# A change to a kernel

A Trainium2 kernel in raw Bass. Each change is traced through the code before it is run; then its result is given, and at the end why.

## The inputs

From the reference program:

~~~python
D_MODEL = 1024
BATCH = 1
SEQ = 256
DEPTH = 2
N_MIXERS = 2
HEAD_DIM = 64
N_Q_HEADS = D_MODEL // HEAD_DIM
N_KV_HEADS = N_Q_HEADS // 4
GQA_GROUP = N_Q_HEADS // N_KV_HEADS
WINDOW = 128
BLOCK = 128
ROT_DIM = HEAD_DIM // 4
ROPE_THETA = 500000.0
LRU_WIDTH = D_MODEL
LRU_BLOCKS = 4
LRU_BLOCK_W = LRU_WIDTH // LRU_BLOCKS
CONV_WIDTH = 4
CONV_LEFT = 2
LRU_C = 8.0
N_EXPERTS = 16
EXPERT_FF = D_MODEL
CAPACITY_FACTOR = 2
LN_EPS = 1e-5
ALPHA = (2 * DEPTH) ** 0.25
BETA = (8 * DEPTH) ** -0.25
N_ATTN_LAYERS = (DEPTH + 1) // 2
N_LRU_LAYERS = DEPTH // 2
GRID_W = 64
CTX_LEN = 256
DEEPNORM_ALPHA = (2 * DEPTH) ** 0.25
DEEPNORM_BETA = (8 * DEPTH) ** -0.25
LN_EPS_2 = 1e-6
N_EVEN = (DEPTH + 1) // 2
N_ODD = DEPTH // 2
GLA_HEADS = 4
GLA_DK = 64
GLA_DV = 128
GLA_QK_W = GLA_HEADS * GLA_DK
GLA_V_W = GLA_HEADS * GLA_DV
GLA_GATE_RANK = 16
GLA_TAU = 16.0
GLA_CHUNK = 64
MLA_HEADS = 8
MLA_NOPE = 64
MLA_ROPE = 32
MLA_V = 64
MLA_Q_RANK = 256
MLA_KV_RANK = 128
Q_BLOCK = 128
def setup_inputs(seed=0):
    out = dict(first_inputs(seed))
    for name, value in second_inputs(seed + 1).items():
        if name != "x":
            out[name + "_2"] = value
    return out
def setup_inputs(seed=0):
    import zlib
    import numpy as np
    out = dict(_drawn_inputs(seed))
    spreads = {}
    factors = {'attn_sink': 8.0,
     'lru_b_rgate': 8.0,
     'lru_b_igate': 8.0,
     'ctx_2': 3.227,
     'ada_b_2': 4.372,
     'gla_b_2': 7.516,
     'gla_norm_g_2': 8.0,
     'mla_q_norm_g_2': 8.0,
     'mla_w_uq_2': 3.756,
     'mla_kv_norm_g_2': 8.0,
     'sgu_b_2': 4.807}
    for name, (base, spread) in spreads.items():
        noise = np.random.default_rng([zlib.crc32(name.encode()), seed]).standard_normal(out[name].shape)
        drawn = base * np.exp(spread * noise) if base else spread * noise
        out[name] = __import__('jax').numpy.asarray(drawn.astype(out[name].dtype))
    for name, factor in factors.items():
        out[name] = (out[name] * factor).astype(out[name].dtype)
    return out
~~~

## The kernel

This version passes the check below. Parts that the changes do not touch are left out, as marked.

~~~python
from contextlib import ExitStack
import numpy as np
import concourse.bass as bass
from concourse import mybir
F32 = mybir.dt.float32
U32 = mybir.dt.uint32
F32R = mybir.dt.float32r
ACT = mybir.ActivationFunctionType
ALU = mybir.AluOpType
AX = mybir.AxisListType
P = 128
D = 1024
S = 256
H = S // P
T = D // P
# ... lines 16 to 19 left out
UNIT = 4096
# ... lines 21 to 37 left out
GH, GK, GV, GR, GCH = 4, 64, 128, 16, 64
# ... lines 39 to 50 left out
NG = 4
# ... lines 52 to 63 left out
ODD_W = (("f", 0), ("sv", 1536), ("su", 1024), ("fg", 512), ("sg", 2048))
CTX_W = {18: ("ctx_kv", C_GK, 512), 20: ("ctx_v_lr", C_GV + 256, 256 + 2 * GR), 22: ("ctx_ckr", C_CKV, CKR)}
# ... lines 66 to 105 left out
    def tell(self, name, *events, by=1):
        self.count[name] = self.count.get(name, 0) + by
        for event in events:
            self.value[event] = (self.sem(name), self.count[name])
        return self.sem(name), by
    def after(self, *event):
        if self.counting:
            return self.value.get(event, (None, 0))
        return self.value[event]
    def now(self, name):
        return self.sem(name), self.count[name]
class Counted:
    def then_inc(self, sem, by):
        return self
# ... lines 120 to 129 left out
    def wait_ge(self, sem, value):
        if self.counting or value <= self.passed.get(id(sem), 0):
            return
        self.passed[id(sem)] = value
        self.engine.wait_ge(sem, value)
# ... lines 135 to 144 left out
        self.bn_stats, self.bn_aggr = pick(engine.bn_stats), pick(engine.bn_aggr)
class ScalarEngine(Engine):
    def bind(self, engine, pick):
        self.copy, self.activation = pick(engine.copy), pick(engine.activation)
# ... lines 149 to 151 left out
class Memory:
    def __init__(self, nc):
        self.nc, self.base, self.at = nc, -(-nc.sbuf_base // 32) * 32, 0
        self.size = (nc.sbuf_top - self.base) // 4
    def place(self, name, at, dims, dt=F32):
        n = int(np.prod(dims))
        assert at + n <= self.size, (name, at + n, self.size)
        handle = self.nc.alloc_sbuf_tensor_at(name, [P, *dims], dt, offset=self.base + 4 * at)
        return handle[tuple(slice(None) for _ in range(len(dims) + 1))]
# ... lines 161 to 197 left out
        at = state["at"] % SLOTS
# ... lines 199 to 222 left out
    for i, (name, _) in enumerate(EVEN_W):
# ... lines 224 to 232 left out
    for name, _ in ODD_W:
# ... lines 234 to 238 left out
class Program:
    def __init__(self, nc, sig, buf, dram, out, rows_dram, counting):
        self.nc, self.sig, self.B, self.d, self.out, self.rows_dram = nc, sig, buf, dram, out, rows_dram
        sig.counting, sig.count = counting, {}
# ... lines 243 to 262 left out
        at = {n: slot for n, slot, _ in self.B.units}
# ... lines 264 to 268 left out
        sig, a = self.sig, self.a
        raw, hi = self.plain(name), self.B.slot_r[self.B.place_of[f"{name}_hi"]]
        before = self.B.before_of[f"{name}_hi"]
# ... lines 272 to 277 left out
    def split_weights_vector(self, name, n=UNIT, rounded_here=False):
        sig, v = self.sig, self.v
        raw, hi = self.plain(name), self.B.slot_r[self.B.place_of[f"{name}_hi"]]
        lo = self.B.slot_r[self.B.place_of[name]]
        if name != "qkv2":
            v.wait_ge(*sig.after("arrived", name))
        if rounded_here and self.B.before_of[f"{name}_hi"] is not None:
            v.wait_ge(*sig.after("free", self.B.before_of[f"{name}_hi"]))
        for i in range(4):
            c = slice(i * n // 4, (i + 1) * n // 4)
            if rounded_here:
                v.tensor_copy(hi[:, c], raw[:, c]).then_inc(*sig.tell("weights_rounded_here", ("rounded", name, i)))
            v.wait_ge(*sig.after("rounded", name, i))
            v.tensor_tensor(lo[:, c], raw[:, c], hi[:, c], ALU.subtract).then_inc(*sig.tell("weights_split", ("weights", name, i)))
    def turn_x_tensor(self, stage, banks):
        sig, pe, x = self.sig, self.pe, self.B.x
        for half in range(H):
# ... lines 295 to 302 left out
        sig, a = self.sig, self.a
# ... lines 304 to 307 left out
    def split_x_vector(self, stage, banks, hi, lo):
        sig, v = self.sig, self.v
        for pair in range(T // 2):
            flat = lambda x: x[:, 2 * pair:2 * pair + 2, :].rearrange("p a b -> p (a b)")
# ... lines 312 to 316 left out
        sig, pe = self.sig, self.pe
        for half in range(H):
# ... lines 319 to 330 left out
        sig, a, d = self.sig, self.a, self.d
        _, gain, bias, i = next(s for s in STAGES if s[0] == stage)
# ... lines 333 to 336 left out
        sig, v, B = self.sig, self.v, self.B
# ... lines 338 to 341 left out
        sig, v, B = self.sig, self.v, self.B
# ... lines 343 to 355 left out
        sig, g, B = self.sig, self.g, self.B
# ... lines 357 to 361 left out
        sig, v, x = self.sig, self.v, self.B.x
        for half in range(H):
# ... lines 364 to 371 left out
        sig, sp, d, B = self.sig, self.sp, self.d, self.B
        sp.dma_start(B.ident, d["k_ident"]).then_inc(*sig.tell("ident_loaded", ("ident",), by=16))
        x_rows = d["x"].rearrange("o (h p) d -> p (o h) d", p=P)
        for half in range(H):
            sp.dma_start(B.x[:, half, :], x_rows[:, half, :]).then_inc(*sig.tell(f"x{half}_loaded", ("x", "input", half), by=16))
        for name, slot, before in B.units:
# ... lines 378 to 392 left out
        for half in range(H):
# ... lines 394 to 397 left out
        sig, sp, d, B = self.sig, self.sp, self.d, self.B
        sp.dma_start(B.window, d["k_window"]).then_inc(*sig.tell("window_loaded", ("window",), by=16))
        for dst, key in ((B.gain, "ln_mix_g"), (B.bias, "ln_mix_b")):
            sp.dma_start(dst, d[key][0].partition_broadcast(P)).then_inc(*sig.tell("first_rows", ("rows", "attention"), by=16))
    def unit_parts(self, name, slot):
# ... lines 403 to 421 left out
        if name.startswith("ctx"):
            _, c0, c = next(w for w in CTX_W.values() if w[0] == name)
# ... lines 424 to 440 left out
    def feature_pair(self, stage, name, w, cols, h, bank, width=P):
        sig, pe = self.sig, self.pe
        for k, c in enumerate(cols):
            for t in range(T):
                pe.wait_ge(*sig.after("weights", name, t // 2))
                pe.wait_ge(*sig.after("features", stage, t // 2))
                last = self.product(bank[0:width, k * S:(k + 1) * S], (w[0][:, t, c:c + width], w[1][:, t, c:c + width]),
                                    (h[0][:, t], h[1][:, t]), start=(t == 0), stop=(t == T - 1))
        return last
    def token_half(self, stage, name, w, c, n, h, half, bank):
        sig, pe = self.sig, self.pe
        rows = slice(half * P, (half + 1) * P)
        for t in range(T):
            pe.wait_ge(*sig.after("weights", name, t // 2))
            pe.wait_ge(*sig.after("features", stage, t // 2))
            last = self.product(bank[:, 0:n], (h[0][:, t, rows], h[1][:, t, rows]), (w[0][:, t, c:c + n], w[1][:, t, c:c + n]),
                                start=(t == 0), stop=(t == T - 1))
        return last
# ... lines 459 to 464 left out
        sig, pe, B, K = self.sig, self.pe, self.B, self.B.bank
# ... lines 466 to 497 left out
        for half in range(H):
# ... lines 499 to 557 left out
    def take_qkv(self, c, half):
        psum = self.B.bank[self.QKV_BANKS[c][half]]
        if c < 2:
            dst = self.B.qkv[:, half, c * 768:c * 768 + 512]
# ... lines 562 to 564 left out
        sig, v, B = self.sig, self.v, self.B
# ... lines 566 to 580 left out
        sig, v, B, K = self.sig, self.v, self.B, self.B.bank
# ... lines 582 to 586 left out
        v.tensor_copy(*self.take_qkv(2, 1)).then_inc(*sig.tell("vector_moved", ("qkv_taken", 2, 1)))
# ... lines 588 to 594 left out
        v.tensor_copy(*self.take_qkv(0, 1)).then_inc(*sig.tell("vector_moved", ("qkv_taken", 0, 1)))
        for c, half in ((2, 0), (2, 1), (0, 0), (0, 1)):
# ... lines 597 to 599 left out
        v.tensor_copy(B.columns, K[6][:, 0:96]).then_inc(*sig.tell("vector_moved", ("columns",)))
        v.wait_ge(*sig.after("qT_turned", 0))
        v.tensor_copy(B.qT[:, 0:2, :].rearrange("p a b -> p (a b)"), K[self.QT_BANKS[0]]).then_inc(*sig.tell("vector_moved", ("qT", 0)))
        v.wait_ge(*sig.after("qkv", 1, 1))
        v.tensor_copy(*self.take_qkv(1, 1)).then_inc(*sig.tell("vector_moved", ("qkv_taken", 1, 1)))
# ... lines 605 to 632 left out
                v.tensor_copy(B.qT[:, 4:6, :].rearrange("p a b -> p (a b)"), K[self.QT_BANKS[2]]).then_inc(*sig.tell("vector_moved", ("qT", 2)))
# ... lines 634 to 636 left out
                v.tensor_copy(B.o[:, i // 2, :], K[self.O_BANKS[i // 2 % 2]][:, 0:S]).then_inc(*sig.tell("vector_moved", ("o", i // 2)))
        self.residual_vector("attention", [K[i] for i in self.OUT_BANKS])
    def attention_scalar(self):
        sig, a, B, K, d = self.sig, self.a, self.B, self.B.bank, self.d
        for dst, src in ((B.sink, d["attn_sink"].rearrange("o h -> (o h)").partition_broadcast(P)), (B.rope, d["k_rope"]),
                         (B.slot_no, d["k_slot"]), (B.router, d["moe_w_router"].rearrange("l (p t) e -> p l t e", t=T))):
# ... lines 643 to 680 left out
    def attention_pool(self):
        sig, g, B, d = self.sig, self.g, self.B, self.d
# ... lines 683 to 688 left out
        for name, key, at in COLUMNS:
            a = d[key]
            names = " ".join(["a", "b", "c"][:len(a.shape) - 1])
            flat = a.rearrange(f"{names} (n k) -> ({names} n) k", k=P)
# ... lines 693 to 695 left out
        for half in range(H):
            self.norm_pool("attention", half)
    def modulation_tensor(self, layer, c):
        sig, pe, B = self.sig, self.pe, self.B
        w = self.plain(f"ada{layer}{c}").rearrange("p (t c) -> p t c", t=T)
        bank = B.bank[6 + c // 4][:, c % 4 * P:c % 4 * P + P]
# ... lines 702 to 707 left out
    def modulation_vector(self, layer):
        sig, v, B = self.sig, self.v, self.B
        v.wait_ge(*sig.after("ada_bias", layer))
        for first in (0, 4):
            n = min(4, NA - first)
            v.wait_ge(*sig.after("modulation_summed", layer, first + n - 1))
            for j in range(PACK):
                part = B.ada_rows[32 * j:32 * j + 2, first:first + n, :]
# ... lines 716 to 718 left out
        sig, g, B = self.sig, self.g, self.B
# ... lines 720 to 725 left out
        sig, g, B = self.sig, self.g, self.B
# ... lines 727 to 736 left out
        sig, v, B = self.sig, self.v, self.B
# ... lines 738 to 749 left out
        sig, pe, B = self.sig, self.pe, self.B
        for _ in range(14):
# ... lines 752 to 779 left out
        for half in range(H):
            tokens(f"v0{half}", "ctx_kv", wk, 256, 256, half)
        yield
        for half in range(H):
# ... lines 784 to 791 left out
        for half in range(H):
# ... lines 793 to 823 left out
        sig, v, B = self.sig, self.v, self.B
        for _ in range(6):
# ... lines 826 to 830 left out
        for _ in range(6):
            yield
        v.wait_ge(*sig.after("ctx_loaded"))
        for half in range(H):
# ... lines 835 to 843 left out
        for half in range(H):
# ... lines 845 to 910 left out
    def side_scalar(self):
        sig, a, B = self.sig, self.a, self.B
        for _ in range(14 + 4):
# ... lines 914 to 936 left out
        for dd in range(2):
            for i in range(2):
# ... lines 939 to 942 left out
                part = B.ctx_sums[:, 1:S + 1] if dd == 0 else B.ctx_sums[:, 0:S]
# ... lines 944 to 953 left out
        sig, g, B, d = self.sig, self.g, self.B, self.d
        self.modulation_store_pool(0)
        for _ in range(7):
# ... lines 957 to 960 left out
        for _ in range(7):
# ... lines 962 to 964 left out
        for _ in range(4 + 5):
# ... lines 966 to 970 left out
        sig, a = self.sig, self.a
        for i, part in enumerate(parts):
# ... lines 973 to 976 left out
        sig, v = self.sig, self.v
# ... lines 978 to 980 left out
        sig, g = self.sig, self.g
# ... lines 982 to 984 left out
        sig, v = self.sig, self.v
        self.rms_vector(f"{who}_latent", ss, KVR)
        v.wait_ge(*sig.after("root_mean", f"{who}_latent"))
        for half in range(H):
# ... lines 989 to 991 left out
        sig, pe, B = self.sig, self.pe, self.B
        pe.wait_ge(*sig.after("latents_scaled", who))
        for half in range(H):
# ... lines 995 to 1003 left out
        pe, B = self.pe, self.B
# ... lines 1005 to 1014 left out
        sig, a = self.sig, self.a
# ... lines 1016 to 1023 left out
        sig, v = self.sig, self.v
# ... lines 1025 to 1029 left out
        sig, pe, B, K = self.sig, self.pe, self.B, self.B.bank
# ... lines 1031 to 1036 left out
        for half in range(H):
            pe.wait_ge(*sig.after("x", BEFORE[stage], half))
        for half in range(H):
# ... lines 1040 to 1046 left out
        for half in range(H):
# ... lines 1048 to 1054 left out
        for half in range(H):
# ... lines 1056 to 1059 left out
        for half in range(H):
# ... lines 1061 to 1076 left out
        for half in range(H):
# ... lines 1078 to 1148 left out
        sig, v, B, K = self.sig, self.v, self.B, self.B.bank
# ... lines 1150 to 1165 left out
        for half in range(H):
# ... lines 1167 to 1173 left out
        for _ in range(CAP // 8):
# ... lines 1175 to 1188 left out
        for half in range(H):
# ... lines 1190 to 1193 left out
        for half in range(H):
# ... lines 1195 to 1200 left out
            v.tensor_copy(B.xs[:, t, :], K[(2, 3, 4, 0, 1)[t % 5]]).then_inc(*sig.tell("vector_moved", ("gathered", stage, t)))
        v.wait_ge(*sig.after("back_turned", stage, 1))
        v.tensor_copy(B.back[:, 2:4, :].rearrange("p a b -> p (a b)"), K[1]).then_inc(*sig.tell("vector_moved", ("back", stage, 1)))
        for half in range(H):
# ... lines 1205 to 1238 left out
        sig, a, B, K = self.sig, self.a, self.B, self.B.bank
# ... lines 1240 to 1245 left out
        for half in range(H):
            a.copy(B.x_high[:, half, :], B.x[:, half, :]).then_inc(*sig.tell("x_high", ("x_high", stage, half)))
        a.wait_ge(*sig.after("top_logit", stage))
        for half in range(H):
# ... lines 1250 to 1279 left out
        for half in range(H):
# ... lines 1281 to 1325 left out
    def recurrent_vector(self):
# ... lines 1327 to 1357 left out
        for pair in range(0, T, 2):
            for j in range(CW):
                for f in (pair, pair + 1):
                    tap = B.padded[:, f, j:j + S]
                    if j == 0:
                        v.wait_ge(*sig.after("lru_input", f // 2))
                        v.tensor_scalar(B.xc[:, f, :], tap, self.column("conv_w", f), self.column("conv_b", f), ALU.mult,
                                        ALU.add).then_inc(*sig.tell("convolved", ("conv", f)))
                    else:
                        v.wait_ge(*sig.after("conv", f))
                        v.scalar_tensor_tensor(B.xc[:, f, :], tap, self.column("conv_w", 8 * j + f), B.xc[:, f, :], ALU.mult,
                                               ALU.add).then_inc(*sig.tell("convolved", ("conv", f)))
        def decays(z):
            for f in range(0, T, 2):
# ... lines 1372 to 1376 left out
                v.scalar_tensor_tensor(B.R[z][:, f:f + 2, :], B.two[k], 1.0, B.R[z][:, f:f + 2, :], ALU.add, ALU.mult).then_inc(
                    *sig.tell("grown", ("grown", z)))
        def scans(z):
# ... lines 1380 to 1387 left out
            for f in range(T):
                v.wait_ge(*sig.after("scan_in", z, f))
                v.tensor_tensor_scan(B.R[z][:, f, back], B.a_buf[z][:, f, back], B.I[z][:, f, back], 0.0, ALU.mult, ALU.add).then_inc(
# ... lines 1391 to 1396 left out
        for f in range(T):
            v.wait_ge(*sig.after("scanned", 1, f))
            v.tensor_tensor(B.R[0][:, f, :], B.R[0][:, f, :], B.R[1][:, f, :], ALU.add).then_inc(*sig.tell("lru_outputs"))
# ... lines 1400 to 1404 left out
    def recurrent_scalar(self):
# ... lines 1406 to 1414 left out
        def inputs(unit, first, job):
            for i in (0, 2):
                a.wait_ge(*sig.after("lru", unit, i))
                f, bank = first + i, K[(4 + job + i // 2) % 8]
                if unit in ("lru2", "lru3"):
                    a.copy(B.padded[:, f:f + 2, 2:S + 2], bank.rearrange("p (a b) -> p a b", a=2)).then_inc(
# ... lines 1421 to 1476 left out
    def modulated_tensor(self, stage, banks):
        sig, pe, B = self.sig, self.pe, self.B
        for half in range(H):
            pe.wait_ge(*sig.after("flat", stage, half))
# ... lines 1481 to 1486 left out
    def modulated_vector(self, stage, banks, slot, hi, lo):
        sig, v, B = self.sig, self.v, self.B
        for half in range(H):
            v.wait_ge(*sig.after("x", BEFORE[stage], half))
            for c in range(2):
                v.bn_stats(B.flat_stats[:, half, 6 * c:6 * c + 6], B.x[:, half, c * 512:(c + 1) * 512]).then_inc(*sig.tell("flat_moments"))
            v.wait_ge(*sig.now("flat_moments"))
            v.bn_aggr(B.flat_mv[:, half, :], B.flat_stats[:, half, :]).then_inc(*sig.tell("flat_moments", ("flat_mean", stage, half)))
        for half in range(H):
            v.wait_ge(*sig.after("flat_mean", stage, half))
            v.tensor_scalar(B.flat_var[:, half:half + 1], B.flat_mv[:, half, 1:2], EPS_SECOND, None, ALU.add).then_inc(
                *sig.tell("flat_variance", ("flat_variance", stage, half)))
        for half in range(H):
            v.wait_ge(*sig.after("flat_deviation", stage, half))
            v.tensor_scalar(B.flat[:, half, :], B.x[:, half, :], B.flat_mv[:, half, 0:1], B.flat_rstd[:, half:half + 1],
                            ALU.subtract, ALU.mult).then_inc(*sig.tell("flat", ("flat", stage, half)))
        v.wait_ge(*sig.after("modulation", 0 if stage == "even" else 1))
        for pair in (0, 2):
            v.wait_ge(*sig.after("flat_turned", stage, pair))
            for t in (2 * pair, 2 * pair + 1):
                v.tensor_scalar(lo[:, t, :], banks[pair][:, (t % 2) * S:(t % 2 + 1) * S], B.mod[:, slot, 1, t:t + 1],
                                B.mod[:, slot, 0, t:t + 1], ALU.mult, ALU.add).then_inc(*sig.tell("modulated", ("modulated", stage, pair)))
# ... lines 1509 to 1513 left out
    def modulated_scalar(self, stage, banks, slot, hi, lo):
        sig, a, B = self.sig, self.a, self.B
        a.wait_ge(*sig.after("modulation", 0 if stage == "even" else 1))
        for pair in (1, 3):
            a.wait_ge(*sig.after("flat_turned", stage, pair))
            for t in (2 * pair, 2 * pair + 1):
                a.activation(lo[:, t, :], banks[pair][:, (t % 2) * S:(t % 2 + 1) * S], ACT.Identity, scale=B.mod[:, slot, 1, t:t + 1],
                             bias=B.mod[:, slot, 0, t:t + 1]).then_inc(*sig.tell("modulated_here", ("modulated", stage, pair)))
        for pair in range(T // 2):
            both = slice(2 * pair, 2 * pair + 2)
            a.wait_ge(*sig.after("modulated", stage, pair))
            a.copy(hi[:, both, :], lo[:, both, :]).then_inc(*sig.tell("h_rounded", ("h_rounded", stage, pair)))
# ... lines 1526 to 1532 left out
    def gated_residual_vector(self, stage, banks, gate, tmp):
        sig, v, x = self.sig, self.v, self.B.x
        v.wait_ge(*sig.after("gate_row", stage))
        for half in range(H):
            for c in range(2):
# ... lines 1538 to 1543 left out
                v.scalar_tensor_tensor(xs, xs, ALPHA, tmp[c], ALU.mult, ALU.add).then_inc(*sig.tell("summed", ("summed", stage, half, c)))
# ... lines 1545 to 1577 left out
    def even_free(self, job):
# ... lines 1579 to 1581 left out
        elif i >= 2:
            pe.wait_ge(*sig.after("modulated", "even", i - 2))
# ... lines 1584 to 1621 left out
    def even_take(self, job):
# ... lines 1623 to 1625 left out
        if job[0:2] in ("cq", "ck"):
            dst = (B.cq if job[0:2] == "cq" else B.ckr)[:, int(job[-1]), :]
# ... lines 1628 to 1630 left out
        dst = {"q": B.qT_gla, "k": B.kT_gla, "gg0": B.ggT[:, 0:2, :], "gg2": B.ggT[:, 2:4, :], "mg0": B.mgT[:, 0:2, :],
               "mg2": B.mgT[:, 2:4, :]}[job]
        return dst.rearrange("p a b -> p (a b)"), bank
    def even_vector(self):
# ... lines 1635 to 1639 left out
        def run(job):
            for j in {"cq": ("cq1",), "ckr": ("ckr1",), "q": ("q",), "v": ("v1",)}.get(job, ()):
                v.wait_ge(*sig.after("even", j))
                if j == "q":
                    v.tensor_scalar(*self.even_take(j), GK ** -0.5, None, ALU.mult).then_inc(*sig.tell("vector_moved", ("even_taken", j)))
                else:
                    v.tensor_copy(*self.even_take(j)).then_inc(*sig.tell("vector_moved", ("even_taken", j)))
        self.even_order("vector", run, self.split_weights_vector, self.linear_vector(), self.latent_vector())
        self.gated_residual_vector("even", [K[i] for i in self.EVEN_OUT], B.even_gate, B.even_tmp)
    def even_scalar(self):
        sig, a, B, K = self.sig, self.a, self.B, self.B.bank
        self.norm_rows_scalar("even")
        for dst, key in ((B.reset, "k_reset"), (B.tri, "k_tri")):
            a.dma_start(dst, self.d[key]).then_inc(*sig.tell("chunk_tables_loaded", ("chunk_tables",), by=16))
# ... lines 1654 to 1657 left out
        def run(job):
            for j in {"lr": ("lr",), "cq": ("cq0",), "ckr": ("ckr0",), "k": ("k",), "v": ("v0",)}.get(job, (job,)):
# ... lines 1660 to 1662 left out
                if j[0:2] in ("gg", "mg"):
                    a.activation(*self.even_take(j), ACT.Silu).then_inc(*sig.tell("scalar_moved", ("even_taken", j)))
                else:
                    a.copy(*self.even_take(j)).then_inc(*sig.tell("scalar_moved", ("even_taken", j)))
# ... lines 1667 to 1673 left out
    def linear_tensor(self):
# ... lines 1675 to 1683 left out
        for dd in range(2):
            for k in range(2):
# ... lines 1686 to 1695 left out
                last.then_inc(*sig.tell("mixed", ("att_product", dd, k)))
# ... lines 1697 to 1704 left out
            last.then_inc(*sig.tell("mixed", ("kend_turned", dd)))
# ... lines 1706 to 1720 left out
        for n, (step, dd) in enumerate(self.LINEAR_STEPS):
# ... lines 1722 to 1728 left out
            last.then_inc(*sig.tell("mixed", ("state_read", dd, step)))
# ... lines 1730 to 1740 left out
            last.then_inc(*sig.tell("mixed", ("state_product", dd, step)))
# ... lines 1742 to 1748 left out
        for half in range(H):
            for pair in range(2):
# ... lines 1751 to 1753 left out
                if half == 1:
                    last.then_inc(*sig.tell("mixed", ("gla_turned", pair)))
    def linear_vector(self):
# ... lines 1757 to 1767 left out
        for dd in range(2):
            for i in range(2):
                back = slice(None) if dd == 0 else slice(None, None, -1)
                v.tensor_tensor_scan(B.bT[:, 2 * dd + i, :][:, back], B.reset[:, dd, :][:, back], B.z_gla[:, 2 * dd + i, :][:, back], 0.0,
                                     ALU.mult, ALU.add).then_inc(*sig.tell("cumulated", ("cumulated",)))
# ... lines 1773 to 1814 left out
        for n, (step, dd) in enumerate(self.LINEAR_STEPS):
# ... lines 1816 to 1823 left out
            for i in range(2):
                for kk in range(2):
                    r = slice(64 * kk, 64 * kk + 64)
                    v.scalar_tensor_tensor(nxt[r, i, kk * GV:(kk + 1) * GV], cur[r, i, kk * GV:(kk + 1) * GV],
                                           B.end[r, dd, i * NCH + c:i * NCH + c + 1],
                                           K[n % 2][r, i * 256 + kk * GV:i * 256 + (kk + 1) * GV], ALU.mult, ALU.add).then_inc(
# ... lines 1830 to 1833 left out
        v.tensor_copy(B.o_gla[:, 1, :], K[3]).then_inc(*sig.tell("vector_moved", ("o_gla", 1)))
# ... lines 1835 to 1839 left out
        for half in range(H):
            for h in range(GH):
                part = B.o_gla[:, half, h * GV:(h + 1) * GV]
                v.tensor_scalar(part, part, B.gla_r[:, GH * half + h:GH * half + h + 1], None, ALU.mult).then_inc(
# ... lines 1844 to 1852 left out
    def linear_scalar(self):
# ... lines 1854 to 1873 left out
        for dd in range(2):
# ... lines 1875 to 1877 left out
            a.copy(B.kend[dd].rearrange("p a b -> p (a b)"), K[(2, 1)[dd]]).then_inc(*sig.tell("scalar_moved", ("kendT", dd)))
# ... lines 1879 to 1882 left out
        a.copy(B.o_gla[:, 0, :], K[2]).then_inc(*sig.tell("scalar_moved", ("o_gla", 0)))
# ... lines 1884 to 1895 left out
    def latent_tensor(self):
# ... lines 1897 to 1936 left out
        for h in range(MH):
            for kind in range(2):
# ... lines 1939 to 1948 left out
                last.then_inc(*sig.tell("mixed", ("latent", n)))
# ... lines 1950 to 1987 left out
    def latent_vector(self):
# ... lines 1989 to 1999 left out
        self.turned_latents_vector(self.beside_bank("lat"), B.latT[:, S:KEYS], B.krT[:, S:KEYS]).then_inc(
            *sig.tell("vector_moved", ("beside_taken", "lat")))
# ... lines 2002 to 2006 left out
        for t in range(KQ):
            v.tensor_scalar(B.cqT[:, t, :], self.beside_bank("cqT")[:, t * S:(t + 1) * S], self.column("q_g", t), None, ALU.mult).then_inc(
                *sig.tell("vector_moved", ("beside_taken", "cqT")))
        yield
        v.wait_ge(*sig.after("beside", "qr1"))
        v.tensor_copy(B.qr[:, 1, :], self.beside_bank("qr1")[:, 0:MH * MR]).then_inc(*sig.tell("vector_moved", ("beside_taken", "qr1")))
# ... lines 2013 to 2016 left out
        for b in range(2):
            v.wait_ge(*sig.after("beside", f"qrT{b}"))
            for i in (0, 2):
                v.tensor_copy(B.qT_lat[MN:MQ, 4 * b + i, :], self.beside_bank(f"qrT{b}")[MR * i:MR * (i + 1), 0:S]).then_inc(
                    *sig.tell("vector_moved", ("beside_taken", f"qrT{b}", 0), ("beside_taken", f"qrT{b}")))
            yield
        yield
        for h in range(MH):
            n = 2 * h
            v.wait_ge(*sig.after("latent", n))
            v.tensor_copy(B.qT_lat[0:MN, h, :], K[4 + n % 4][0:MN, 0:S]).then_inc(
                *sig.tell("vector_moved", ("latent_taken", n), ("heads_lat", h, 0)))
            if h % 2:
                v.wait_ge(*sig.after("latT"))
                v.tensor_copy(B.kT_lat[MN:MQ, h, :], B.krT).then_inc(*sig.tell("vector_moved", ("heads_lat", h, 2)))
            yield
        for kt in (1, 3):
            n = 2 * MH + kt
            v.wait_ge(*sig.after("latent", n))
            v.tensor_copy(B.vals_lat[:, kt, :], K[4 + n % 4]).then_inc(*sig.tell("vector_moved", ("latent_taken", n)))
# ... lines 2037 to 2059 left out
    def latent_scalar(self):
# ... lines 2061 to 2071 left out
        a.copy(B.qr[:, 0, :], self.beside_bank("qr0")[:, 0:MH * MR]).then_inc(*sig.tell("scalar_moved", ("beside_taken", "qr0")))
        yield
        yield
        for b in range(2):
            a.wait_ge(*sig.after("beside", f"qrT{b}"))
            for i in (1, 3):
                a.copy(B.qT_lat[MN:MQ, 4 * b + i, :], self.beside_bank(f"qrT{b}")[MR * i:MR * (i + 1), 0:S]).then_inc(
# ... lines 2079 to 2081 left out
        for h in range(MH):
            n = 2 * h + 1
            a.wait_ge(*sig.after("latent", n))
            a.copy(B.kT_lat[0:MN, h, :], K[4 + n % 4][0:MN, :]).then_inc(
                *sig.tell("scalar_moved", ("latent_taken", n), ("heads_lat", h, 1)))
            if h % 2 == 0:
                a.wait_ge(*sig.after("latT"))
                a.copy(B.kT_lat[MN:MQ, h, :], B.krT).then_inc(*sig.tell("scalar_moved", ("heads_lat", h, 2)))
            yield
        for kt in (0, 2):
            n = 2 * MH + kt
            a.wait_ge(*sig.after("latent", n))
            a.copy(B.vals_lat[:, kt, :], K[4 + n % 4]).then_inc(*sig.tell("scalar_moved", ("latent_taken", n)))
        yield
        for n in range(NB + 4):
# ... lines 2097 to 2102 left out
            if 2 <= n < NB + 2:
# ... lines 2104 to 2108 left out
                a.copy(B.pT_lat[h % 2][:, :, half * P:(half + 1) * P], self.latent_bank("t", i).rearrange("p (a b) -> p a b", a=KT)).then_inc(
# ... lines 2110 to 2115 left out
    def rotate_vector(self, heads, n, tmp, ready0, ready1, name, event):
# ... lines 2117 to 2120 left out
        for half in range(H):
            a, b = heads[:, half, :, 0:MR // 2], heads[:, half, :, MR // 2:MR]
            cos = B.axial[:, half, 0:1, :].to_broadcast([P, n, MR // 2])
            sin = B.axial[:, half, 1:2, :].to_broadcast([P, n, MR // 2])
            v.tensor_tensor(tmp[0], a, cos, ALU.mult).then_inc(*sig.tell("axial_turns"))
            v.tensor_tensor(tmp[1], b, sin, ALU.mult).then_inc(*sig.tell("axial_turns"))
            v.tensor_tensor(tmp[2], a, sin, ALU.mult).then_inc(*sig.tell("axial_turns"))
            v.tensor_tensor(tmp[3], b, cos, ALU.mult).then_inc(*sig.tell("axial_turns"))
            v.wait_ge(*sig.now("axial_turns"))
            v.tensor_tensor(a, tmp[0], tmp[1], ALU.subtract).then_inc(*sig.tell(name))
            v.tensor_tensor(b, tmp[2], tmp[3], ALU.add).then_inc(*sig.tell(name, event(half)))
            v.wait_ge(*sig.now(name))
    def odd_tensor(self):
# ... lines 2134 to 2188 stand in the diff
        self.split_weights_vector("odd_f")
        self.split_weights_vector("odd_sv")
# ... lines 2191 to 2232 stand in the diff
    def odd_scalar(self):
        sig, a, B, K, d = self.sig, self.a, self.B, self.B.bank, self.d
        self.norm_rows_scalar("odd")
        for dst, src in ((B.dft_n, d["k_dft_n"]), (B.dft_c, d["k_dft_c"]), (B.sgu, d["sgu_w_2"][0].rearrange("g t s -> t g s")),
                         (B.sgu_b, d["sgu_b_2"][0].rearrange("g t -> (g t)").partition_broadcast(P))):
            a.dma_start(dst, src).then_inc(*sig.tell("odd_tables_loaded", ("odd_tables",), by=16))
        a.wait_ge(*sig.after("ada_stored", 1))
        a.dma_start(B.odd_gate, self.rows_dram[1][0, 2 * D:3 * D].partition_broadcast(P)).then_inc(
            *sig.tell("gate1_row_loaded", ("gate_row", "odd"), by=16))
        self.modulated_scalar("odd", K, 2, B.h_hi["odd"], B.h_raw["odd"])
        self.split_weights_scalar("odd_f")
        self.split_weights_scalar("odd_sv")
        flat = lambda ap: ap.rearrange("p a b -> p (a b)")
        a.wait_ge(*sig.after("odd", 0))
        a.copy(flat(B.fT[:, 0:2, :]), K[4]).then_inc(*sig.tell("scalar_moved", ("odd_taken", 0)))
# ... lines 2248 to 2269 stand in the diff
        g.wait_ge(*sig.after("v_variance"))
        g.tensor_tensor(B.v_rs, B.v_var, B.minus_half[:, 0:H * NG], ALU.pow).then_inc(*sig.tell("v_deviation", ("v_deviation",)))
        for half in range(H):
            self.norm_pool("odd", half)
    def tensor_program(self):
        side = self.side_tensor()
        self.attention_tensor()
        self.experts_tensor(0, side)
# ... lines 2278 to 2310 left out
def buffers(nc, ctx):
# ... lines 2312 to 2314 left out
    B.ident, B.gain, B.bias = M.take("ident", P), M.take("norm_gain", D), M.take("norm_bias", D)
# ... lines 2316 to 2327 left out
    B.slot.append(M.place("weight_spare", B.spare_at, [UNIT]))
# ... lines 2329 to 2340 left out
    B.sm = [M.place(f"scores{i}", lo_at + i * H * S, [H, S]) for i in range(3)]
    B.o = M.place("attention_out", o_at, [T, S])
# ... lines 2343 to 2345 left out
    B.scale = [M.place(f"scale{i}", lo_at + 3 * H * S + i * H * P, [H, P]) for i in range(2)]
# ... lines 2347 to 2351 left out
    B.x_low = M.place("x_low", xT_at, [H, D], F32R)
    B.back = M.place("back", xT_at, [NE // PACK, S])
# ... lines 2354 to 2358 left out
    B.place, B.gated = M.take("place", H, NE), M.take("gated", H, NE * CAP)
# ... lines 2360 to 2363 left out
    B.ada_rows = M.place("ada_rows", M.at, [NA, P])
# ... lines 2365 to 2382 left out
    B.I = [M.take("i0", T, S), M.place("i1", padded_at, [T, S])]
# ... lines 2384 to 2391 left out
    B.even_tmp = [M.place(f"even_tmp{i}", at + 512 * i, [512]) for i in range(2)]
    at = M.at
    B.vals, B.even_gate = M.take("gla_values", H, GH * GV), M.place("gate0", at, [D])
# ... lines 2395 to 2399 left out
    B.state = [[M.place(f"state{dd}{i}", h_at + 512 * (2 * dd + i), [2, 2 * GV]) for i in range(2)] for dd in range(2)]
    B.att = [M.place(f"att{dd}", h_at + 2048 + 1024 * dd, [4, 2 * P]) for dd in range(2)]
    flat_at = M.at
    B.flat_stats, B.flat_mv = M.take("flat_stats", H, 12), M.take("flat_mv", H, 2)
    B.flat_rstd, B.flat_var, B.flat = M.take("flat_rstd", H), M.take("flat_var", H), M.take("flat", H, D)
# ... lines 2405 to 2420 left out
    B.qr_tmp = [M.take(f"qr_tmp{i}", MH, MR // 2) for i in range(4)]
    assert M.at <= ring + (SLOTS - 2) * UNIT
    B.kT_lat, B.vals_lat = M.take("mla_kT", MH, KEYS), M.take("mla_values", KT, MH * MV)
    B.pr, B.pT_lat = [M.take(f"mla_scores{i}", KEYS) for i in range(3)], [M.take(f"mla_pT{i}", KT, S) for i in range(2)]
    B.lat_neg, B.lat_tot = M.take("mla_neg", NB), M.take("mla_tot", NB)
    assert M.at <= room
    M.at = room
    B.dft_n, B.dft_c = M.take("dft_n", H, 2, S), M.take("dft_c", 2 * P)
    B.sgu, B.sgu_b, B.odd_gate = M.take("sgu", NG, P), M.take("sgu_b", NG * P), M.take("gate1", D)
    B.odd_tmp, B.sguT = [M.take(f"odd_tmp{i}", 512) for i in range(2)], M.take("sguT", NG, P)
    _, B.h_hi["odd"] = M.take_both("odd_h_hi", T, S)
    fc_at = M.at
    B.h_raw["odd"], B.h_lo["odd"] = M.take_both("odd_h", T, S)
    B.fc = M.place("fc", fc_at, [H, 2 * NG * P])
    B.fT, B.fgT, B.uT, B.sgT = (M.take(n, NG, S) for n in ("fT", "fgT", "uT", "sgT"))
    B.v_odd, B.yT_odd = M.take("v_tokens", H, NG * P), M.take("odd_yT", T, S)
    B.v_stats, B.v_mv = M.take("v_stats", H * NG, 6), M.take("v_mv", H * NG, 2)
    B.v_rs, B.v_var = M.take("v_rs", H * NG), M.take("v_var", H * NG)
    assert M.at <= M.size
    return B
def build(nc, dram, out):
    with ExitStack() as ctx:
        rows_dram = [nc.dram_tensor(f"ada_rows{i}", [2, 3 * D], F32, kind="Internal").ap() for i in range(DEPTH)]
        sig, buf = Signals(nc, ctx), buffers(nc, ctx)
        for counting in (True, False):
            Program(nc, sig, buf, dram, out, rows_dram, counting).build()
_INS = ['x', 'attn_w_qkv', 'attn_w_o', 'attn_sink', 'lru_w_in', 'lru_conv_w', 'lru_conv_b', 'lru_w_rgate', 'lru_b_rgate',
# ... lines 2448 to 2463 left out
~~~

## The check

Each version is built for the chip and then run in the instruction-level simulator with its race detector on. The run must end, and the outputs must be finite and agree with the reference within bounds. A version can fail by a data race, a semaphore race, a deadlock, NaN or inf, wrong values, a read of memory that it has not written, or a refusal by the build. The simulator fills memory that was never written with NaN and refuses most reads of bytes that still belong to an earlier tile.

## Change 1, to the kernel above

~~~diff
--- before.py
+++ after.py
@@ -2134,55 +2134,58 @@
         sig, pe, B, K = self.sig, self.pe, self.B, self.B.bank
         h = B.h_hi["odd"], B.h_lo["odd"]
         self.modulated_tensor("odd", K)
-        job = 0
-        for name, _ in ODD_W:
+        def projection(name):
             w = self.unit(f"odd_{name}")
             for i in range(2):
-                if job >= 8:
-                    pe.wait_ge(*sig.after("odd_taken", job - 8))
-                elif job >= 4:
-                    pe.wait_ge(*sig.after("modulated", "odd", job - 4))
-                bank = K[(4 + job) % 8]
+                job = self.ODD_JOBS.index(f"{name}{i}")
+                pe.wait_ge(*sig.after(*self.ODD_AFTER[job]))
                 if name == "sv":
-                    last = self.token_half("odd", f"odd_{name}", w, 0, 512, h, i, bank)
+                    last = self.token_half("odd", f"odd_{name}", w, 0, 512, h, i, K[self.ODD_BANKS[job]])
                 else:
-                    last = self.feature_pair("odd", f"odd_{name}", w, [2 * i * P, (2 * i + 1) * P], h, bank)
+                    last = self.feature_pair("odd", f"odd_{name}", w, [2 * i * P, (2 * i + 1) * P], h, K[self.ODD_BANKS[job]])
                 last.then_inc(*sig.tell("projected", ("odd", job), ("free", f"odd_{name}"), ("free", f"odd_{name}_hi")))
-                job += 1
+        projection("f")
+        projection("sv")
+        projection("su")
         pe.wait_ge(*sig.after("odd_tables"))
+        for g in range(NG):
+            pe.wait_ge(*sig.after(*(("modulated", "odd", g) if g in (2, 3) else ("odd_taken", g))))
+            for half in range(H):
+                last = pe.matmul(K[self.FC_BANKS[g]][:, half * 2 * P:(half + 1) * 2 * P], B.fT[:, g, half * P:(half + 1) * P], B.dft_c,
+                                 start=True, stop=True)
+            last.then_inc(*sig.tell("mixed", ("fc_product", g)))
         pe.wait_ge(*sig.after("odd_taken", 2))
         for g in range(NG):
             last = pe.transpose(K[6][:, g * P:(g + 1) * P], B.sgu[:, g, :], B.ident)
         last.then_inc(*sig.tell("mixed", ("sgu_turned",)))
-        for n in range(2 * NG):
-            g, bank = n // 2, K[(7 + n) % 8]
-            if n < 7:
-                pe.wait_ge(*sig.after("odd_taken", 3 + n))
-            else:
-                pe.wait_ge(*sig.after("sguT"))
-            if n % 2 == 0:
-                for half in range(H):
-                    last = pe.matmul(bank[:, half * 2 * P:(half + 1) * 2 * P], B.fT[:, g, half * P:(half + 1) * P], B.dft_c,
-                                     start=True, stop=True)
-                last.then_inc(*sig.tell("mixed", ("fc_product", g)))
-            else:
-                pe.wait_ge(*sig.after("fc", g))
-                for j in range(4):
-                    c0 = g * 2 * P + j % 2 * P
-                    last = pe.matmul(bank[:, 0:S], B.fc[:, j // 2, c0:c0 + P], B.dft_n[:, j // 2, j % 2, :], start=(j == 0), stop=(j == 3))
-                last.then_inc(*sig.tell("mixed", ("fr_product", g)))
+        projection("fg")
+        pe.wait_ge(*sig.after("odd_taken", 3))
+        for g in range(NG):
+            pe.wait_ge(*sig.after("fc", g))
+            for j in range(4):
+                c0 = g * 2 * P + j % 2 * P
+                last = pe.matmul(self.fr_place(g), B.fc[:, j // 2, c0:c0 + P], B.dft_n[:, j // 2, j % 2, :], start=(j == 0), stop=(j == 3))
+            last.then_inc(*sig.tell("mixed", ("fr_product", g)))
         pe.wait_ge(*sig.after("sguT"))
         pe.wait_ge(*sig.after("v_normed"))
         for g in range(NG):
-            bank = K[(7 + 2 * NG + g) % 8]
-            pe.wait_ge(*(sig.after("fc", g // 2) if g % 2 == 0 else sig.after("odd_y", g // 2)))
             for half in range(H):
-                last = pe.matmul(bank[:, half * P:(half + 1) * P], B.v_odd[:, half, g * P:(g + 1) * P], B.sguT[:, g, :],
+                last = pe.matmul(self.sgu_place(g)[:, half * P:(half + 1) * P], B.v_odd[:, half, g * P:(g + 1) * P], B.sguT[:, g, :],
                                  start=True, stop=True)
             last.then_inc(*sig.tell("mixed", ("sgu_product", g)))
+        projection("sg")
         self.out_product_tensor("odd", [K[i] for i in self.ODD_OUT], B.yT_odd, lambda j: ("odd_y", j), ("odd_out0", "odd_out1"),
-                                (("fc", 2), ("odd_y", 2), ("fc", 3), ("odd_y", 3)))
-    ODD_OUT = (3, 4, 5, 6)
+                                (("odd_taken", 6), ("odd_taken", 7), ("sgu_sum", 1), ("sgu_sum", 3)))
+    ODD_JOBS = tuple(f"{name}{i}" for name, _ in ODD_W for i in range(2))
+    ODD_BANKS = (4, 5, 6, 7, 0, 1, 0, 1, 4, 5)
+    ODD_AFTER = (("ident",), ("ident",), ("ident",), ("ident",), ("modulated", "odd", 0), ("modulated", "odd", 1),
+                 ("odd_taken", 4), ("odd_taken", 5), ("fc", 0), ("fc", 1))
+    FC_BANKS = (4, 5, 2, 3)
+    ODD_OUT = (0, 1, 3, 6)
+    def fr_place(self, g):
+        return self.B.bank[(7, 2)[g // 2]][:, g % 2 * S:(g % 2 + 1) * S]
+    def sgu_place(self, g):
+        return self.B.bank[(3, 6)[g // 2]][:, g % 2 * S:(g % 2 + 1) * S]
     def odd_vector(self):
         sig, v, B, K = self.sig, self.v, self.B, self.B.bank
         self.modulated_vector("odd", K, 2, B.h_hi["odd"], B.h_raw["odd"])
@@ -2191,42 +2194,47 @@
         v.wait_ge(*sig.after("odd", 1))
         v.tensor_copy(B.fT[:, 2:4, :].rearrange("p a b -> p (a b)"), K[5]).then_inc(*sig.tell("vector_moved", ("odd_taken", 1)))
         self.split_weights_vector("odd_su")
-        self.split_weights_vector("odd_fg")
-        self.split_weights_vector("odd_sg")
-        v.wait_ge(*sig.after("sgu_turned"))
-        v.tensor_copy(B.sguT.rearrange("p a b -> p (a b)"), K[6]).then_inc(*sig.tell("vector_moved", ("sguT",)))
         part = lambda i: B.v_odd[:, i // NG, (i % NG) * P:(i % NG + 1) * P]
-        v.wait_ge(*sig.after("odd_taken", 2))
-        v.wait_ge(*sig.after("odd_taken", 3))
-        for i in range(H * NG):
-            v.bn_stats(B.v_stats[:, i, :], part(i)).then_inc(*sig.tell("v_moments"))
+        for half in range(H):
+            v.wait_ge(*sig.after("odd_taken", 2 + half))
+            for i in range(half * NG, (half + 1) * NG):
+                v.bn_stats(B.v_stats[:, i, :], part(i)).then_inc(*sig.tell("v_moments"))
         v.wait_ge(*sig.now("v_moments"))
         for i in range(H * NG):
             v.bn_aggr(B.v_mv[:, i, :], B.v_stats[:, i, :]).then_inc(*sig.tell("v_moments"))
         v.wait_ge(*sig.now("v_moments"))
         v.tensor_scalar(B.v_var, B.v_mv[:, :, 1], 1.0, EPS_SECOND, ALU.mult, ALU.add).then_inc(*sig.tell("v_variance", ("v_variance",)))
+        self.split_weights_vector("odd_fg")
         v.wait_ge(*sig.after("v_deviation"))
         for i in range(H * NG):
             v.tensor_scalar(part(i), part(i), B.v_mv[:, i, 0:1], B.v_rs[:, i:i + 1], ALU.subtract, ALU.mult).then_inc(
                 *sig.tell("v_normed", ("v_normed",)))
+        for g in (1, 3):
+            v.wait_ge(*sig.after("fc_product", g))
+            v.tensor_copy(B.fc[:, :, g * 2 * P:(g + 1) * 2 * P], K[self.FC_BANKS[g]].rearrange("p (a b) -> p a b", a=H)).then_inc(
+                *sig.tell("vector_moved", ("fc", g)))
+        v.wait_ge(*sig.after("sgu_turned"))
+        v.tensor_copy(B.sguT.rearrange("p a b -> p (a b)"), K[6]).then_inc(*sig.tell("vector_moved", ("sguT",)))
+        self.split_weights_vector("odd_sg")
         for g in range(NG):
-            if g % 2:
-                v.wait_ge(*sig.after("fc_product", g))
-                v.tensor_copy(B.fc[:, :, g * 2 * P:(g + 1) * 2 * P], K[(7 + 2 * g) % 8].rearrange("p (a b) -> p a b", a=H)).then_inc(
-                    *sig.tell("vector_moved", ("fc", g)))
             v.wait_ge(*sig.after("fr_product", g))
             v.wait_ge(*sig.after("odd_taken", 6 + g // 2))
-            v.tensor_tensor(B.yT_odd[:, g, :], K[(8 + 2 * g) % 8][:, 0:S], B.fgT[:, g, :], ALU.mult).then_inc(*sig.tell("odd_y", ("odd_y", g)))
+            v.tensor_tensor(B.yT_odd[:, g, :], self.fr_place(g), B.fgT[:, g, :], ALU.mult).then_inc(*sig.tell("odd_y", ("odd_y", g)))
         v.wait_ge(*sig.after("odd_tables"))
         for g in range(NG):
             y = B.yT_odd[:, NG + g, :]
             v.wait_ge(*sig.after("sgu_product", g))
-            v.tensor_tensor(y.rearrange("p (h t) -> p h t", h=H), K[(7 + 2 * NG + g) % 8][:, 0:S].rearrange("p (h t) -> p h t", h=H),
-                            B.sgu_b[:, g * P:(g + 1) * P].unsqueeze(1).to_broadcast([P, H, P]), ALU.add).then_inc(*sig.tell("sgu_steps"))
-            v.wait_ge(*sig.now("sgu_steps"))
+            v.tensor_tensor(y.rearrange("p (h t) -> p h t", h=H), self.sgu_place(g).rearrange("p (h t) -> p h t", h=H),
+                            B.sgu_b[:, g * P:(g + 1) * P].unsqueeze(1).to_broadcast([P, H, P]), ALU.add).then_inc(
+                *sig.tell("sgu_steps", ("sgu_sum", g)))
+        for g in range(NG):
+            y = B.yT_odd[:, NG + g, :]
+            v.wait_ge(*sig.after("sgu_sum", g))
             v.wait_ge(*sig.after("odd_taken", 4 + g // 2))
-            v.tensor_tensor(y, y, B.uT[:, g, :], ALU.mult).then_inc(*sig.tell("sgu_steps"))
-            v.wait_ge(*sig.now("sgu_steps"))
+            v.tensor_tensor(y, y, B.uT[:, g, :], ALU.mult).then_inc(*sig.tell("sgu_steps", ("sgu_gelu", g)))
+        for g in range(NG):
+            y = B.yT_odd[:, NG + g, :]
+            v.wait_ge(*sig.after("sgu_gelu", g))
             v.wait_ge(*sig.after("odd_taken", 8 + g // 2))
             v.tensor_tensor(y, y, B.sgT[:, g, :], ALU.mult).then_inc(*sig.tell("odd_y", ("odd_y", NG + g)))
         self.gated_residual_vector("odd", [K[i] for i in self.ODD_OUT], B.odd_gate, B.odd_tmp)
@@ -2248,22 +2256,22 @@
         self.split_weights_scalar("odd_su")
         for job in (2, 3):
             a.wait_ge(*sig.after("odd", job))
-            a.activation(B.v_odd[:, job - 2, :], K[(4 + job) % 8], ACT.Gelu).then_inc(*sig.tell("scalar_moved", ("odd_taken", job)))
+            a.activation(B.v_odd[:, job - 2, :], K[self.ODD_BANKS[job]], ACT.Gelu).then_inc(*sig.tell("scalar_moved", ("odd_taken", job)))
         self.split_weights_scalar("odd_fg")
         for job in (4, 5):
             a.wait_ge(*sig.after("odd", job))
-            a.activation(flat(B.uT[:, 2 * (job - 4):2 * (job - 4) + 2, :]), K[(4 + job) % 8], ACT.Gelu).then_inc(
+            a.activation(flat(B.uT[:, 2 * (job - 4):2 * (job - 4) + 2, :]), K[self.ODD_BANKS[job]], ACT.Gelu).then_inc(
                 *sig.tell("scalar_moved", ("odd_taken", job)))
+        for g in (0, 2):
+            a.wait_ge(*sig.after("fc_product", g))
+            a.copy(B.fc[:, :, g * 2 * P:(g + 1) * 2 * P], K[self.FC_BANKS[g]].rearrange("p (a b) -> p a b", a=H)).then_inc(
+                *sig.tell("scalar_moved", ("fc", g)))
         self.split_weights_scalar("odd_sg")
         for job in (6, 7, 8, 9):
             dst = B.fgT if job < 8 else B.sgT
             a.wait_ge(*sig.after("odd", job))
-            a.activation(flat(dst[:, job % 2 * 2:job % 2 * 2 + 2, :]), K[(4 + job) % 8], ACT.Silu).then_inc(
+            a.activation(flat(dst[:, job % 2 * 2:job % 2 * 2 + 2, :]), K[self.ODD_BANKS[job]], ACT.Silu).then_inc(
                 *sig.tell("scalar_moved", ("odd_taken", job)))
-        for g in range(0, NG, 2):
-            a.wait_ge(*sig.after("fc_product", g))
-            a.copy(B.fc[:, :, g * 2 * P:(g + 1) * 2 * P], K[(7 + 2 * g) % 8].rearrange("p (a b) -> p a b", a=H)).then_inc(
-                *sig.tell("scalar_moved", ("fc", g)))
     def odd_pool(self):
         sig, g, B = self.sig, self.g, self.B
         self.modulated_pool("odd")
~~~

### Trace

1. The hunks, in order.
 - `odd_tensor`: the job loop becomes `projection(name)` with tables `ODD_JOBS`, `ODD_BANKS` = (4,5,6,7,0,1,0,1,4,5) and `ODD_AFTER`. PE order is now f, sv, su, four fc products, sgu transposes, fg, four fr products, four sgu products, sg, out. Banks are `FC_BANKS` = (4,5,2,3), fr in halves of 7 and 2, sgu in halves of 3 and 6, and `ODD_OUT` = (0,1,3,6).
 - `odd_vector`: v statistics are split by half, `split_weights_vector("odd_fg")` and `("odd_sg")` move, copies of fc 1 and 3 move before the sg split, and the sgu chain becomes three loops with new events `sgu_sum` and `sgu_gelu`.
 - `odd_scalar`: banks come from `ODD_BANKS`, and copies of fc 0 and 2 move ahead of the sg split and of the Silu jobs.

2. Job indices. `ODD_JOBS` is f0 f1 sv0 sv1 su0 su1 fg0 fg1 sg0 sg1, so jobs 0 to 9. Job 4 writes bank 0 after `("modulated", "odd", 0)`, and job 5 writes bank 1 after pair 1; both banks held the turned pairs. Jobs 6 and 7 reuse 0 and 1 after `odd_taken` 4 and 5. Jobs 8 and 9 reuse 4 and 5 after `fc` 0 and 1. Jobs 0 to 3 wait on `("ident",)`, which is told by the `ident_loaded` DMA; before, they had no wait of their own either. Bank reuse closes for the projections.

3. fc products. g=0 writes bank 4 after `odd_taken` 0, and g=1 writes bank 5 after `odd_taken` 1. g=2 and g=3 write banks 2 and 3 after modulated pairs 2 and 3. The operand `B.fT[:, g, ...]` comes from `odd_taken` 0 (planes 0:2) and 1 (planes 2:4), both waited for by g=1. `B.dft_c` is covered by the `odd_tables` wait. These writes are ordered.

4. Other bank reuse. The transposes into bank 6 follow `odd_taken` 2. fr g=0 in bank 7 follows `odd_taken` 3. fr g=2 in bank 2 follows `fc` 2. sgu g=0 in bank 3 follows `fc` 3, which was met by fr g=3. sgu g=2 in bank 6 follows `sguT`. The out product waits on `odd_taken` 6 and 7 and `sgu_sum` 1 and 3, one per bank in 0, 1, 3, 6. Each first write to a bank has its reader's event.

5. Do half-bank neighbours collide? fr g=0 uses bank 7 columns 0:256, and g=1 uses columns 256:512 of the same bank. The vector read of g=0 waits only on `fr_product` 0 and `odd_taken` 6. PE's writes for g=1 wait on `fc` 1, which the vector told long before. Nothing holds g=1 until the g=0 read ends, or the read until g=1 ends. The Trainium skill's PSUM page says that two engines on one bank and quadrant collide even at disjoint columns, and that the chip does not arbitrate. The same holds for bank 2 (fr 2, 3) and banks 3 and 6 (sgu pairs). This is an exposure; whether it is met depends on timing, since the vector also has the sg split first.

6. Does moving the fc copies earlier touch live memory? The buffers read:
 `fc_at = M.at`
 `B.h_raw["odd"], B.h_lo["odd"] = M.take_both("odd_h", T, S)`
 `B.fc = M.place("fc", fc_at, [H, 2 * NG * P])`
 `odd_h` covers T*S = 8*256 = 2048 words from `fc_at`. `fc` covers 2*2*4*128 = 2048 words from `fc_at`. The body of `take_both` is left out, but it hands back two names for one allocation here, and `fc_at` is the mark just before it. So `fc` lies on top of `h_lo["odd"]`, word for word.

7. Who still reads `h_lo`? `h = B.h_hi["odd"], B.h_lo["odd"]` goes into every `projection`. `feature_pair` passes `(h[0][:, t], h[1][:, t])` to `product` for t = 0..7, and `token_half` passes the same pair. In the old order all ten jobs came before the first fc product on PE, and the copies waited on `fc_product`, so `h_lo` was dead by then. In the new order the fc products stand after su, with fg and sg still to come.

8. First trip by hand. Scalar, after the Gelu of job 5, runs `a.wait_ge(*sig.after("fc_product", 0))` and copies into `B.fc[:, :, 0:256]`: words 0..255 and 1024..1279 of the region. Those are `h_lo` planes t=0 and t=4. PE job 6 (fg0) reads `h_lo` at t=0 and t=4 for each of its two column groups. Its waits are `odd_taken` 4, the weights events of `odd_fg`, and the old `features` events.

9. Is there an order between them? Scalar waits on `fc_product` 0, which PE tells before fg. Nothing makes scalar wait for `("odd", 6)` or `("odd", 7)` before the copy; those waits stand after the fc copies and after `split_weights_scalar("odd_sg")`. From PE's side, job 6 waits for `odd_taken` 4 and job 7 for `odd_taken` 5, both before scalar's fc copies. The `odd_fg` weights are split by the vector before its fc copies, so that event proves nothing about fc either. `("fc", g)` is first waited on by PE after fg. The writes and the fg reads are unordered.

10. The other copies. Vector's g=1 writes words 256..511 and 1280..1535 (t=1 and 5), and g=3 writes t=3 and 7. They wait on `fc_product` 1 and 3, `v_deviation` and vector order, none of which follows the fg projection. Scalar's g=2 hits t=2 and 6. All eight planes of `h_lo` are exposed.

11. The last projection. sg runs after the fr products, which waited on `fc` 0 to 3. Its reads of `h_lo` are ordered after the copies and so find DFT products in place of the low part of h. On a chip that gives wrong sg gates on every schedule, but later than the unordered fg reads.

12. Deadlock check. Vector's fc copies need `fc_product` 1 and 3, which PE reaches after su with weights already split. Scalar's copies need `fc_product` 0 and 2 likewise. fg needs `odd_fg`, split before these copies on both engines. fr needs fc, sgu needs `sguT` and `v_normed`, and sg needs the later split. The printed waits show no cycle. The ring slot dependence of `odd_sg` is left out; the printed order does not make fg wait on it.

13. The sgu chain: `sgu_sum` g, then `sgu_gelu` g, then `odd_y` 4+g, each on its own event and on `odd_taken` 4/5 and 8/9. The in-place y steps stay ordered.

14. Weighing. Certain by the printed lines: the fc copies write over `h_lo` while the fg projection may still be reading it, with no semaphore between. A detector of unordered accesses meets this first, on any schedule. Behind it stand the corrupted sg projection and the shared-bank reads of step 5, also a conflict of the B kind. The forecast is a data race between the scalar or vector writes of `B.fc` and PE's reads of `B.h_lo["odd"]`.

Verdict before the run: it fails with a data race (chance of passing: 3 in 100).

### Result

The version failed with a data race.

~~~text
RaceCondition: Single-core race (core 0)
WRITE(fc_260) without proper synchronization with prior op READ(odd_h_rounded_258) which is PE instruction #4655, but this WRITE is only synchronized with PE instructions through #4643.
Prior Instruction I-6171 :  PE Matmult out=[dt.float32@bank0_set:[[512, 128], [1, 256]]] in=[dt.float32r@odd_h_rounded_258_set:[[2048, 128], [1, 256]], dt.float32r@weight_ring3_rounded_78_set:[[4096, 128], [1, 128]]] start_tensor_calc=False stop_tensor_calc=False tile_size=(128, 128) tile_position=(0, 0) 
Current Instruction I-9239 : ACT TensorCopy wait:S[mixed]>=43 out=[dt.float32@fc_260_set:[[2048, 128], [1024, 2], [1, 256]]] in=[dt.float32@bank4_set:[[512, 128], [1, 512]]]  update:S[scalar_moved]++1
~~~

## Trying a fix

Steps 6 to 9 found this: the ACT copy I-9239, holding only `mixed` 43, writes `fc_260` over `odd_h_rounded_258`, read by PE #4655; its ordering ends at #4643. Waiting cannot save step 11's sg, so `fc` needs other words: `yT_odd`'s, whose planes g and 4+g die with `fr_product` g.

~~~diff
--- before.py
+++ after.py
@@ -2438,9 +2438,8 @@
     B.odd_tmp, B.sguT = [M.take(f"odd_tmp{i}", 512) for i in range(2)], M.take("sguT", NG, P)
     _, B.h_hi["odd"] = M.take_both("odd_h_hi", T, S)
-    fc_at = M.at
     B.h_raw["odd"], B.h_lo["odd"] = M.take_both("odd_h", T, S)
-    B.fc = M.place("fc", fc_at, [H, 2 * NG * P])
     B.fT, B.fgT, B.uT, B.sgT = (M.take(n, NG, S) for n in ("fT", "fgT", "uT", "sgT"))
-    B.v_odd, B.yT_odd = M.take("v_tokens", H, NG * P), M.take("odd_yT", T, S)
+    B.v_odd, fc_at = M.take("v_tokens", H, NG * P), M.at
+    B.yT_odd, B.fc = M.take("odd_yT", T, S), M.place("fc", fc_at, [H, 2 * NG * P])
     B.v_stats, B.v_mv = M.take("v_stats", H * NG, 6), M.take("v_mv", H * NG, 2)
     B.v_rs, B.v_var = M.take("v_rs", H * NG), M.take("v_var", H * NG)
~~~

`h_lo` now lives through sg. Both views span 2048 words, so the space total stays. `yT_odd` plane g is written after `fr_product` g, and plane 4+g after `sgu_product` g, later on PE; each follows the last read of the `fc` words beneath. Risks: an earlier tenant of `yT_odd`'s words, now overwritten sooner, lies in left-out lines, and the shared banks of step 5 remain. Both look less likely than a pass. Chance of passing: 83 in 100.

The patched version failed with a data race.

~~~text
PsumBankConflict: PSUM bank conflict (core 0): DVE READ(bank7) and the earlier PE WRITE(bank7) both use PSUM bank 7, partitions 0-31, and nothing orders them: the earlier instruction is PE instruction #4757 and engine DVE is only synchronized with PE instructions through #4753. Two engines may not access one 2048-byte PSUM bank within the same 32-partition quadrant at the same time, reads included and whether or not their bytes overlap (here partitions 0-127 on PE and 0-127 on DVE): the bank is one single-ported RAM per partition and the hardware does not arbitrate. On trn2 the NEFF runs to completion and NRT reports TRAINIUM_NC_ERROR_TYPE_PSUM_COLLISION (NRT_EXEC_COMPLETED_WITH_ERR, code 1004), a colliding read can return corrupted data and a colliding Activation or DVE write is mostly dropped; measured for every pairing of a PE write, an Activation read or write and a DVE read or write in one block, clean across quadrants and across banks. Order the two with a semaphore wait, or put them on different banks. (neuron-cc's scheduler fences such pairs, in a pass concourse does not run;
~~~

### A second try, on top of the first

The run shows the first fault gone: the `fc` copies and the `h_lo` reads are no longer named, and a second fault that they hid shows, the exposure of step 5. Each fr product takes four matmuls; the gap from #4753 to #4757 fits fr g=1 after g=0. `fr_place(0)` and `fr_place(1)` are halves of bank 7, but the DVE read for g=0 waits only on `fr_product` 0, so PE may still write the other half. The change's line sharing banks through `g // 2` set this off. The same slip stands in bank 2 for fr 2 and 3, and in banks 3 and 6 for the sgu pairs. Each read must wait for its pair's second product, `g | 1`; separate banks would disturb the change's table.

~~~diff
--- before.py
+++ after.py
@@ -2218,5 +2218,5 @@
         self.split_weights_vector("odd_sg")
         for g in range(NG):
-            v.wait_ge(*sig.after("fr_product", g))
+            v.wait_ge(*sig.after("fr_product", g | 1))
             v.wait_ge(*sig.after("odd_taken", 6 + g // 2))
             v.tensor_tensor(B.yT_odd[:, g, :], self.fr_place(g), B.fgT[:, g, :], ALU.mult).then_inc(*sig.tell("odd_y", ("odd_y", g)))
@@ -2224,5 +2224,5 @@
         for g in range(NG):
             y = B.yT_odd[:, NG + g, :]
-            v.wait_ge(*sig.after("sgu_product", g))
+            v.wait_ge(*sig.after("sgu_product", g | 1))
             v.tensor_tensor(y.rearrange("p (h t) -> p h t", h=H), self.sgu_place(g).rearrange("p (h t) -> p h t", h=H),
                             B.sgu_b[:, g * P:(g + 1) * P].unsqueeze(1).to_broadcast([P, H, P]), ALU.add).then_inc(
~~~

With both writers of a shared bank finished before its first DVE read, no pair is left open, and the out product already waits for `sgu_sum` 1 and 3 before reusing banks 3 and 6. No cycle arises: the second products need only `fc`, `sguT`, `v_normed` and `odd_taken` events told before these reads. The counts stay. A further conflict in left-out lines remains possible, but a pass is likelier. Chance of passing: 90 in 100.

The patched version passed the check.

The check reports no conflict, so the patch cures both faults and keeps the change's order of products; it was not run on a chip. It gives up the overlap of the DVE read for an even g with PE's second product in the shared bank. Only bank 7 was seen to fail: the waits for banks 2, 3 and 6 rest on the printed lines. The second try's "waits only on `fr_product` 0" is too short: that read also waits on `odd_taken` 6, but this event follows only the first fg job, which PE issues before the fr products. The first try's worry about an earlier tenant, a guess at left-out lines, met no objection.

## Why change 1 failed

The first rule comes from the message: a write needs synchronization with earlier reads of its bytes. Before the change the overlay of `fc` was safe because all ten projections preceded the first fc product on PE, and each copy waited on `fc_product`.

The second rule is the bank rule of the Trainium skill's PSUM page. Before the change each fr and sgu product had a whole bank, `(7 + n) % 8` or `(7 + 2 * NG + g) % 8`, so a wait on its own event was enough.

A chip is open to both: the skill's overview calls unsynced concurrent access to one memory a real hazard. The bank collision needs the two accesses to meet in time. The sg fault does not depend on timing, since sg's reads come after all four copies by the code's own waits.

The trace in hindsight. The forecast was right. Steps 6 to 9 decided the first failure. Step 6 leaned on the left-out body of `take_both`, and the first message confirms the overlap. Step 8's g=0 copy is the one named there. Step 5 decided the second failure: bank 7 was reported once the first fault was gone. The check asked for order and found none, so timing, on which step 5 left the matter open, did not decide it there. Step 11's sg corruption was not run to its own failure, and neither were the pairs of banks 2, 3 and 6. Step 12's ring-slot doubt about a deadlock is answered by the patched version, which keeps the same order of splits and projections, moves `fc` and otherwise only makes waits stricter, and ran to its end.

To carry over. When a change moves reads past the first writes of another buffer, check which buffers share an address with the operands read, since an overlay that was safe by program order loses that protection. When it packs two products into one PSUM bank and the same quadrants, order each engine's read against the writes of both: the first read can wait for both products, or the second product can wait for the first read.
